# A change to a kernel

A Trainium2 kernel in Tile. Each change is traced through the code before it is run; then its result is given, and at the end why.

## The inputs

From the reference program:

~~~python
D_MODEL = 1024
BATCH = 1
SEQ = 1024
DEPTH = 2
DEC_BATCH = 8
DEC_SEQ = 16
PAST_LEN = 512
CHUNK = 64
HEAD_DIM = 64
Q_BLOCK = 128
H_A = 8
FORGET_BIAS_INIT = 3.0
H_B = 8
B_LEFT_CHUNKS = 8
B_REL_CLIP = 128
H_C = 16
HKV_C = 2
G_C = H_C // HKV_C
WINDOW = 128
C_LEFT_CHUNKS = WINDOW // CHUNK
T5_BUCKETS = 32
T5_MAX_DIST = 128
D_FF = -(-8 * D_MODEL // (3 * 256)) * 256
EPS = 1e-6
N_EVEN = (DEPTH + 1) // 2
N_ODD = DEPTH // 2
W_A = H_A * HEAD_DIM
W_B = H_B * HEAD_DIM
EVEN_IN = 3 * W_A + 3 * W_B + H_A
ODD_IN = (H_C + 2 * HKV_C) * HEAD_DIM
kernel_name = 'fox_chunkband_swa_sink_stream_step'
_drawn_inputs = setup_inputs
def setup_inputs(seed: int = 0) -> dict:
    key = jax.random.key(seed)
    ks = iter(jax.random.split(key, 32))
    def nrm(shape, scale=1.0):
        return jax.random.normal(next(ks), shape, jnp.float32) * scale
    lb = min(B_LEFT_CHUNKS * CHUNK, PAST_LEN)
    lc = min(C_LEFT_CHUNKS * CHUNK, PAST_LEN)
    return {
        'x_prompt': nrm((BATCH, SEQ, D_MODEL)),
        'x_sample': nrm((DEC_BATCH, DEC_SEQ, D_MODEL)),
        'cache_a_k': nrm((N_EVEN, DEC_BATCH, PAST_LEN, H_A, HEAD_DIM)),
        'cache_a_v': nrm((N_EVEN, DEC_BATCH, PAST_LEN, H_A, HEAD_DIM)),
        'cache_a_logf': jax.nn.log_sigmoid(FORGET_BIAS_INIT + nrm((N_EVEN, DEC_BATCH, PAST_LEN, H_A))),
        'cache_b_k': nrm((N_EVEN, DEC_BATCH, lb, H_B, HEAD_DIM)),
        'cache_b_v': nrm((N_EVEN, DEC_BATCH, lb, H_B, HEAD_DIM)),
        'cache_c_k': nrm((N_ODD, DEC_BATCH, lc, HKV_C, HEAD_DIM)),
        'cache_c_v': nrm((N_ODD, DEC_BATCH, lc, HKV_C, HEAD_DIM)),
        'norm_mix': 1.0 + nrm((DEPTH, D_MODEL), 0.05),
        'norm_ffn': 1.0 + nrm((DEPTH, D_MODEL), 0.05),
        'norm_final': 1.0 + nrm((D_MODEL,), 0.05),
        'w_in_even': nrm((N_EVEN, D_MODEL, EVEN_IN), D_MODEL ** -0.5),
        'b_forget': FORGET_BIAS_INIT + nrm((N_EVEN, H_A), 0.5),
        'rel_bias_b': nrm((N_EVEN, 2 * B_REL_CLIP + 1, H_B), 0.1),
        'w_out_even': nrm((N_EVEN, W_A + W_B, D_MODEL), (W_A + W_B) ** -0.5),
        'w_in_odd': nrm((N_ODD, D_MODEL, ODD_IN), D_MODEL ** -0.5),
        'sinks_c': nrm((N_ODD, H_C), 0.5),
        'w_out_odd': nrm((N_ODD, H_C * HEAD_DIM, D_MODEL), (H_C * HEAD_DIM) ** -0.5),
        't5_bias': nrm((T5_BUCKETS, H_C), 0.1),
        'w_ffn_in': nrm((DEPTH, D_MODEL, 2 * D_FF), D_MODEL ** -0.5),
        'w_ffn_out': nrm((DEPTH, D_FF, D_MODEL), D_FF ** -0.5),
    }
def setup_inputs(seed=0):
    import zlib
    import numpy as np
    out = dict(_drawn_inputs(seed))
    spreads = {}
    factors = {'rel_bias_b': 7.75, 'sinks_c': 8.0, 't5_bias': 5.037}
    for name, (base, spread) in spreads.items():
        noise = np.random.default_rng([zlib.crc32(name.encode()), seed]).standard_normal(out[name].shape)
        drawn = base * np.exp(spread * noise) if base else spread * noise
        out[name] = __import__('jax').numpy.asarray(drawn.astype(out[name].dtype))
    for name, factor in factors.items():
        out[name] = (out[name] * factor).astype(out[name].dtype)
    return out
~~~

## The kernel

This version passes the check below. Parts that the changes do not touch are left out, as marked.

~~~python
from contextlib import ExitStack
import numpy as np
import concourse.bacc as bacc
import concourse.bass as bass
import concourse.tile as tile
from concourse import bass_utils, mybir
from concourse._compat import with_exitstack
from concourse.masks import make_identity
F32 = mybir.dt.float32
F32R = mybir.dt.float32r
BF16 = mybir.dt.bfloat16
AF = mybir.ActivationFunctionType
# ... lines 13 to 15 left out
P = 128
D = 1024
KT = D // P
NP = 1024
NS = 128
T = NP + NS
CHUNKS = [(0, 384), (384, 768), (768, T)]
FIRST = [(0, 128), (128, 384), (384, 768), (768, T)]
HALF = T // 2
QW = HALF // 2
HD = 64
FF = 2816
NF = FF // P
PAST = 512
SK = PAST + 16
CK = 128 + 16
VW = 264
# ... lines 33 to 49 left out
def model(ctx: ExitStack, tc: tile.TileContext, I, O):
    nc = tc.nc
    V, A, G, S, E = nc.vector, nc.scalar, nc.gpsimd, nc.sync, nc.tensor
    cons = ctx.enter_context(tc.tile_pool(name="cons", bufs=1))
    dr = ctx.enter_context(tc.tile_pool(name="dr", bufs=1, space=DRAM))
    def sb(name, side="left"):
# ... lines 56 to 58 left out
    wp = ctx.enter_context(sb("w"))
# ... lines 60 to 76 left out
    qs = {k: dr.tile([8, P, NP], F32, name=f"qs_{k}") for k in "ab"}
    kh = {k: dr.tile([512, NP], F32, name=f"kh_{k}") for k in "ab"}
    kl = {k: dr.tile([512, NP], F32, name=f"kl_{k}") for k in "ab"}
    kh["c"] = dr.tile([P, NP], F32, name="kh_c")
    kl["c"] = dr.tile([P, NP], F32, name="kl_c")
    vs = {k: dr.tile([P, 8, 8, P], F32, name=f"vs_{k}") for k in "ab"}
    vs["c"] = dr.tile([P, 8, 2, P], F32, name="vs_c")
    qsm = {k: dr.tile([P, 4, NS], F32, name=f"qsm_{k}") for k in "ab"}
    ksm = {k: dr.tile([P, 4, NS], F32, name=f"ksm_{k}") for k in "ab"}
    vsm = {k: dr.tile([NS, 512], F32, name=f"vsm_{k}") for k in "ab"}
    qsm["c"] = dr.tile([16, HD, NS], F32, name="qsm_c")
    ksm["c"] = dr.tile([P, NS], F32, name="ksm_c")
    vsm["c"] = dr.tile([NS, P], F32, name="vsm_c")
    cpd = dr.tile([8, NP], F32, name="cpd")
    lsd = dr.tile([8, NS], F32, name="lsd")
    csd = dr.tile([64, SK], F32, name="csd")
    od = [dr.tile([KT, P, T], F32, name=f"od_{i}") for i in range(2)]
    xd = dr.tile([2, P, KT, HALF], F32, name="xd")
    hd = dr.tile([4, P, T], F32, name="hd")
    hds = dr.tile([NF // 2, 7, P, HALF], F32, name="hds")
    uid = [0]
    def nm(s):
        uid[0] += 1
        return f"{s}_{uid[0]}"
# ... lines 101 to 104 left out
    def load_constants():
        S.dma_start(gains, I["gains"])
        mraw = wp.tile([P, 4 * VW], F32, name="mraw", tag="wr", bufs=3)[:, :P + 16]
        S.dma_start(mraw, I["masks"])
        V.tensor_copy(maskb, mraw[:, :P])
        V.tensor_copy(mask16, mraw[:, P:])
        S.dma_start(bfg, I["bforget"])
        S.dma_start(nsink, I["sinks"])
        V.tensor_scalar(nsink, nsink, -1.0, None, ALU.mult)
    def raw_weights(src):
        n = int(np.prod(src.shape[1:]))
        raw = wp.tile([P, 4 * VW], F32, name=nm("wr"), tag="wr", bufs=3)
        S.dma_start(raw[:, :n], src)
        return raw[:, :n]
    def parts(raw, other=None, eng=G):
        op, bufs = other or (wp, 3)
        hl = op.tile([P, 2, D if other else 4 * VW], F32R, name=nm("wh"), tag="wh", bufs=bufs)
# ... lines 122 to 124 left out
    def weights(src, shape, other=None, eng=G):
        f = lambda t: t.rearrange("p (a b) -> p a b", b=shape[1])
        return tuple(f(t) for t in parts(raw_weights(src), other, eng))
    def passes(out, wts, acts, first=True, last=True, seen=False):
        n = len(wts)
        for i, ((wh_, wl_), (xh_, xl_)) in enumerate(zip(wts, acts)):
# ... lines 131 to 133 left out
    def add_square(pool, st, k, src, eng=G, tag="ta"):
# ... lines 135 to 141 left out
        if 0 < k < KT - 1:
            eng.tensor_tensor(st["acc"], st["acc"], sq, ALU.add)
# ... lines 144 to 147 left out
    def norm_rstd(pool, st):
# ... lines 149 to 151 left out
        A.activation(r0, o, AF.Sqrt, bias=eps, scale=1.0 / D)
        V.tensor_scalar(ms, o, 1.0 / D, eps, ALU.mult, ALU.add)
        V.reciprocal(r0, r0)
        V.tensor_tensor(ms, ms, r0, ALU.mult)
        V.scalar_tensor_tensor(ms, ms, -0.5, r0, ALU.mult, ALU.mult)
        st["rs"] = rs = tl("rs", "rs", 2)
        V.scalar_tensor_tensor(rs, ms, 1.5, r0, ALU.add, ALU.mult)
    def scaled(out, src, k, gi, rs):
        V.scalar_tensor_tensor(out, src, gains[:, gi, k:k + 1], rs, ALU.mult, ALU.mult)
# ... lines 161 to 178 left out
    def chunk_steps(src, act, get, finish, pieces, w=None):
        st = {"w": w} if w else {}
        def part(ci, g):
# ... lines 182 to 191 left out
            if g == pieces - 1:
                finish(st.pop(("o", ci)), c0, c1)
        return [[((c[3] - c[2]) * 10 // pieces, lambda ci=ci, g=g: part(ci, g)) for g in range(pieces)]
                for ci, c in enumerate(act)]
    def proj_q(src, act, pool, dst_heads, dst_sample, w=None):
        def finish(o, c0, c1):
            w = min(c1, NP) - c0
# ... lines 199 to 201 left out
            V.scalar_tensor_tensor(ql_[:, :w], o[:, :w], -SCALE, qh_[:, :w], ALU.mult, ALU.subtract)
            for r in range(2):
                S.dma_start(dst_heads[r][0:HD, c0:c0 + w], f32(qh_)[r * HD:(r + 1) * HD, :w])
                S.dma_start(dst_heads[r][HD:P, c0:c0 + w], f32(ql_)[r * HD:(r + 1) * HD, :w])
            if c1 > NP:
                qf = pool.tile([P, NS], F32, name=nm("qf"), tag="qf", bufs=1)
                A.activation(qf, o[:, w:w + NS], AF.Copy, scale=-SCALE)
                S.dma_start(dst_sample, qf)
        return chunk_steps(src, act, ps_any, finish, 1, w)
    def proj_qc(j, act, pool, tiles):
        def finish(o, c0, c1):
            if c0 == 0:
                tiles[j] = pool.tile([P, 2, NP], F32R, name=nm("q"), tag="q", bufs=2)
            w = min(c1, NP) - c0
            for r in range(2):
                a, b = slice(r * HD, (r + 1) * HD), slice((1 - r) * HD, (2 - r) * HD)
                hi = tiles[j][a, r, c0:c0 + w]
                A.activation(hi, o[a, :w], AF.Copy, scale=-SCALE)
                V.scalar_tensor_tensor(tiles[j][b, r, c0:c0 + w], o[a, :w], -SCALE, hi, ALU.mult, ALU.subtract)
            if c1 > NP:
                qf = pool.tile([P, NS], F32, name=nm("qf"), tag="qf", bufs=1)
                A.activation(qf, o[:, w:w + NS], AF.Copy, scale=-SCALE)
                S.dma_start(qsm["c"][2 * j:2 * j + 2], qf)
        return [s_ for l in chunk_steps(I["w_qc"][j], act, lambda: ps("m"), finish, 4) for s_ in l]
    def proj_k(src, act, pool, out, dst_hi, dst_lo, dst_sample):
        def finish(o, c0, c1):
            w = min(c1, NP) - c0
# ... lines 229 to 231 left out
            kh_ = pool.tile([P, c1 - c0], F32R, name=nm("khs"), tag="sth", bufs=2)
            kl_ = pool.tile([P, c1 - c0], F32R, name=nm("kls"), tag="stl", bufs=2)
            A.copy(kh_[:, :w], o[:, :w])
            V.tensor_tensor(kl_[:, :w], o[:, :w], kh_[:, :w], ALU.subtract)
            S.dma_start(dst_hi[:, c0:c0 + w], f32(kh_)[:, :w])
            S.dma_start(dst_lo[:, c0:c0 + w], f32(kl_)[:, :w])
            if c1 > NP:
                S.dma_start(dst_sample, kf[:, w:w + NS])
        return chunk_steps(src, act, ps_any, finish, 1)
    def proj_v(srcs, width, act, pool, nh, dst_out, dst_hl, dst_sample, gate=None):
# ... lines 242 to 244 left out
        nv = nh * HD
        for tt in range(T // P):
# ... lines 247 to 258 left out
            if gate is not None:
                V.tensor_tensor(gate[:, tt * 8:(tt + 1) * 8], o[:, 256:264], bfg, ALU.add)
            if tt < NP // P:
                vt = pool.tile([P, 4, P], F32R, name=nm("vt"), tag="vt", bufs=2)
                ov = o[:, :nv].rearrange("p (h d) -> p h d", d=HD)
                A.copy(vt[:, :nh, 0:HD], ov)
                V.tensor_tensor(vt[:, :nh, HD:P], ov, vt[:, :nh, 0:HD], ALU.subtract)
                S.dma_start(dst_hl(tt), f32(vt)[:, :nh, :])
            else:
                S.dma_start(dst_sample, vf[:, :nv])
    def proj_vt(src, act, pool, out, dst_hl, dst_sample):
        full = pool.tile([P, T], F32, name="vtf")
        done = [0]
        def finish(o, c0, c1):
# ... lines 273 to 275 left out
            while (done[0] + 1) * P <= c1:
# ... lines 277 to 280 left out
                if tt < NP // P:
                    vt = pool.tile([P, 2, P], F32R, name=nm("vt"), tag="vt", bufs=2)
                    ov = pt[:, c].rearrange("p (h d) -> p h d", d=HD)
                    A.copy(vt[:, :, 0:HD], ov)
                    V.tensor_tensor(vt[:, :, HD:P], ov, vt[:, :, 0:HD], ALU.subtract)
                    S.dma_start(dst_hl[:, tt], f32(vt))
                else:
                    vn = pool.tile([P, P], F32, name=nm("vn"), tag="vn", bufs=1)
                    A.copy(vn, pt[:, c])
                    S.dma_start(dst_sample, vn)
        return chunk_steps(src, act, ps_any, finish, 1)
    def softmax(pool, t, segs, n, mins):
        for i, (sp, c0, c1, bias) in enumerate(segs):
            init = mins[:, i - 1:i] if i else BIG
            V.tensor_tensor_reduce(t[:, c0:c1], sp, bias, 1.0, init, ALU.add, ALU.min, mins[:, i:i + 1])
        m = mins[:, len(segs) - 1:len(segs)]
        den = mins[:, 2:3]
        A.activation(t[:, :n], t[:, :n], AF.Exp, bias=m, scale=-1.0, accum_out=den)
        rd = mins[:, 3:4]
        V.reciprocal(rd, den)
        return rd
    def attn_load(pool, kind, h):
        q = pool.tile([P, NP], F32R, name=nm("q"), tag="q", bufs=2)
        kh_ = pool.tile([P, NP], F32R, name=nm("kh"), tag="kh", bufs=2)
        kl_ = pool.tile([P, NP], F32R, name=nm("kl"), tag="kl", bufs=2)
        v = pool.tile([P, 8, P], F32R, name=nm("v"), tag="v", bufs=2)
        S.dma_start(f32(q), qs[kind][h])
        for r in range(2):
            S.dma_start(f32(kh_)[r * HD:(r + 1) * HD], kh[kind][h * HD:(h + 1) * HD])
            S.dma_start(f32(kl_)[r * HD:(r + 1) * HD], kl[kind][h * HD:(h + 1) * HD])
        S.dma_start(f32(v), vs[kind][:, :, h, :])
        bt = pool.tile([P, NP], F32, name=nm("bt"), tag="bt", bufs=2)
        if kind == "a":
            S.dma_start(bt, cpd[h:h + 1, :].broadcast_to([P, NP]))
        else:
# ... lines 316 to 323 stand in the diff
            bias = pool.tile([P, NP], F32, name=nm("bq"), tag="bq", bufs=2)
            G.tensor_tensor(bias[:, :n], bt[:, :n], cqp[:, tq, h:h + 1].to_broadcast([P, n]),
# ... lines 326 to 332 stand in the diff
        for c0, c1 in split(n):
            sp = ps("s")
            w = c1 - c0
            k0 = kb0 * P + c0
            E.matmul(sp[:, :w], qt, kh_[:, k0:k0 + w], start=True, stop=False)
            dg = kind == "a" and c1 == n
            E.matmul(sp[:, :w], qt, kl_[:, k0:k0 + w], start=False, stop=not dg)
            if dg:
                E.matmul(sp[:, w - P:w], identb, maskb, start=False, stop=True)
            segs.append((sp[:, :w], c0, c1, bias[:, c0:c1]))
        un[tq] = kb0, t, softmax(pool, t, segs, n, mins)
    def transpose_step(pool, i, j, un):
        te, to = 2 * i, 2 * i + 1
        pt = ps("t")
        ph = pool.tile([P, 2, 256], F32R, name=nm("ph"), tag="ph", bufs=4)
        pl = pool.tile([P, 2, 256], F32R, name=nm("pl"), tag="pl", bufs=4)
        cols = []
        for jj in range(2):
            kb = un["b0"] + j + jj
            for s_, tq in ((0, to), (1, te)):
                kb0, tl, _ = un[tq]
                col = jj * 256 + s_ * P
                if kb0 <= kb <= tq:
                    cols.append(col)
                    E.transpose(pt[:, col:col + P], tl[:, (kb - kb0) * P:(kb - kb0 + 1) * P], ident)
                else:
                    for z in (ph, pl):
                        G.memset(f32(z)[:, jj, s_ * P:(s_ + 1) * P], 0.0)
        lo_, hi_ = cols[0], cols[-1] + P
        fh = ph.rearrange("p a b -> p (a b)")[:, lo_:hi_]
        fl = pl.rearrange("p a b -> p (a b)")[:, lo_:hi_]
# ... lines 364 to 371 stand in the diff
        ph, pl = un.pop(("p", j))
        for jj in range(2):
            vb = v[:, un["b0"] + j + jj, :]
            E.matmul(op[:, :256], vb, ph[:, jj, :], start=j + jj == 0, stop=False)
# ... lines 376 to 393 stand in the diff
        while any(p < len(l) for p, l in zip(pos, lists)):
            i = min((i for i, l in enumerate(lists) if pos[i] < len(l)),
                    key=lambda i: (done[i] + lists[i][pos[i]][0] / 2) / tot[i])
            out.append(lists[i][pos[i]])
            done[i] += out[-1][0]
            pos[i] += 1
        return out
    def run(steps):
# ... lines 402 to 419 stand in the diff
                    ts = [(4 * 109, lambda i=i, j=j, un=un: transpose_step(late["p"], i, j, un))
                          for j in range(0, nb, 2)]
                    vs_ = [(4 * 109, lambda kind=kind, h=h, i=i, j=j, nb=nb, un=un:
                            value_step(late["p"], kind, h, i, j, nb, un)) for j in range(0, nb, 2)]
                    ap.append((ts, vs_))
        vals = [z for _, v in ap for z in v]
        seq, n = [], 0
        for ts, _ in ap:
            seq.append([])
            for z in ts:
                seq[-1].append(z)
                if n > 1:
# ... lines 432 to 464 stand in the diff
                G.tensor_tensor(bias, bias, cqs[:, b:b + 1].to_broadcast([P, SK]), ALU.subtract)
                G.tensor_tensor(bias[:, PAST:], bias[:, PAST:], mask16, ALU.add)
# ... lines 467 to 472 stand in the diff
            for p in range(4):
                E.matmul(sp[p * 32:(p + 1) * 32], qbd[b % 2][:, p], un["kt"][:, p, c0:c1], start=True, stop=True)
            un["s"].append((sp, c0, c1, un["bias"][:, c0:c1]))
            if c == 1:
                un["t"] = t = pool.tile([P, SK], F32, name=nm("st"), tag="st", bufs=2)
                mins = pool.tile([P, 4], F32, name=nm("smins"), tag="mins", bufs=6)
                un["rd"] = softmax(pool, t, un["s"], SK, mins)
        def trans(un):
            un["p"] = pts = pool.tile([P, 5, P], F32, name=nm("spt"), tag="spt", bufs=1)
            pt = ps("t")
            for kb in range(4):
                E.transpose(pt[:, kb * P:(kb + 1) * P], un["t"][:, kb * P:(kb + 1) * P], ident)
            A.copy(pts[:, 0:4, :].rearrange("p a b -> p (a b)"), pt)
            un["o"] = pt = ps("o")
            E.transpose(pt[:16, 256:384], un["t"][:, PAST:SK], ident)
            A.copy(pts[:16, 4, :], pt[:16, 256:384])
        def values(un):
            op, pts = un["o"], un["p"]
            for kb in range(5):
                for p in range(4):
                    c = slice(p * 32, (p + 1) * 32)
                    lhs = pts[:, kb, c] if kb < 4 else pts[:16, 4, c]
                    rhs = un["vt"][:, kb, p * P:(p + 1) * P] if kb < 4 else un["vn"][:, p * P:(p + 1) * P]
                    E.matmul(op[c, :P], lhs, rhs, start=kb == 0, stop=kb == 4, skip_group_check=True)
            un["of"] = of = pool.tile([P, P], F32, name=nm("sof"), tag="sof", bufs=1)
            A.activation(of, op[:, :P], AF.Copy, scale=un["rd"])
        def turn(ki, b, un):
            if b == 0:
                st["o"] = pool.tile([P, 4, NS], F32, name=nm("osamp"), tag="osamp")
            osamp, op = st["o"], un["o"][:, P:2 * P]
            E.transpose(op, un["of"], ident)
            for r in range(2):
                src = op[r * HD:(r + 1) * HD].rearrange("p (a r t) -> p a r t", r=2, t=16)[:, :, r]
# ... lines 506 to 525 stand in the diff
        V.tensor_tensor_reduce(t[:, :n], sp, bias, 1.0, sk, ALU.add, ALU.min, m[:, 0:1])
        G.tensor_copy(t[:, n:n + 1], sk)
        A.activation(t[:, :n + 1], t[:, :n + 1], AF.Exp, bias=m[:, 0:1], scale=-1.0, accum_out=m[:, 1:2])
        V.reciprocal(m[:, 2:3], m[:, 1:2])
        if eng is A:
            A.activation(t[:, :n], t[:, :n], AF.Copy, scale=m[:, 2:3])
        elif eng is G:
            G.tensor_tensor(t[:, :n], t[:, :n], m[:, 2:3].to_broadcast([P, n]), ALU.mult)
        else:
            V.tensor_scalar(t[:, :n], t[:, :n], m[:, 2:3], None, ALU.mult)
        return t
    def c_scores(pool, j, t_, q, kh_, kl_, bt):
        nb = 1 if t_ == 0 else 2
        n = nb * P
        k0 = (t_ + 1 - nb) * P
        sp = ps("s")
        for r in range(2):
            qt = q[:, r, t_ * P:(t_ + 1) * P]
            so = sp[:, r * 256:r * 256 + n]
            E.matmul(so, qt, kh_[:, k0:k0 + n], start=r == 0, stop=False, skip_group_check=True)
            E.matmul(so, qt, kl_[:, k0:k0 + n], start=False, stop=True, skip_group_check=True)
        return [c_soft(pool, sp[:, r * 256:r * 256 + n], bt[:, r, 256 - n:], n,
# ... lines 548 to 561 left out
    def c_values(pool, j, t_, un):
# ... lines 563 to 569 left out
        tmp = pool.tile([HD, 256], F32, name=nm("ot"), tag="ot", bufs=1)
        if t_ % 2 == 0:
            pair["ob"] = pool.tile([HD, 2, 256], F32, name=nm("ob"), tag="ob", bufs=2)
        ob = pair["ob"]
        A.copy(tmp, op[HD:P, :256])
        split_r = lambda z: z.rearrange("p (r t) -> p r t", r=2)
        V.tensor_tensor(ob[:, :, t_ % 2 * P:(t_ % 2 + 1) * P], split_r(op[0:HD, :256]), split_r(tmp), ALU.add)
        if t_ % 2:
            for r in range(2):
                S.dma_start(od[1][j, r * HD:(r + 1) * HD, (t_ - 1) * P:(t_ + 1) * P], ob[:, r])
    def c_steps(pool, qt):
        sc, ap = [], []
        ld = {}
        def load(j):
            kv = j // 4
            if j % 4 == 0:
                kh_ = pool.tile([P, NP], F32R, name=nm("kh"), tag="kh", bufs=1)
                kl_ = pool.tile([P, NP], F32R, name=nm("kl"), tag="kl", bufs=1)
                v = pool.tile([P, 8, P], F32R, name=nm("v"), tag="v", bufs=1)
                for r in range(2):
                    S.dma_start(f32(kh_)[r * HD:(r + 1) * HD], kh["c"][kv * HD:(kv + 1) * HD])
                    S.dma_start(f32(kl_)[r * HD:(r + 1) * HD], kl["c"][kv * HD:(kv + 1) * HD])
                S.dma_start(f32(v), vs["c"][:, :, kv, :])
                ld["kv", kv] = kh_, kl_, v
            bt = pool.tile([P, 2, 256], F32, name=nm("bt"), tag="bt", bufs=2)
            S.dma_start(bt, I["bias_c"][2 * j:2 * j + 2].rearrange("r p k -> p r k"))
            G.tensor_scalar(bt, bt, -1.0, 1.0, ALU.mult, ALU.mult)
            ld[j] = qt[j], bt
        def scores(j, t_, un):
            q, bt = ld[j]
            kh_, kl_, un["v"] = ld["kv", j // 4]
            un["t"] = c_scores(pool, j, t_, q, kh_, kl_, bt)
        for j in range(8):
            for t_ in range(8):
                un = {}
                nb = 1 if t_ == 0 else 2
                s_ = [(0, lambda j=j: load(j))] if t_ == 0 else []
                sc.append(s_ + [(nb * 214, lambda j=j, t_=t_, un=un: scores(j, t_, un))])
                ap.append([(nb * 218, lambda t_=t_, un=un: c_transpose(pool, t_, un)),
                           (nb * 218, lambda j=j, t_=t_, un=un: c_values(pool, j, t_, un))])
        out = [sc[0], sc[1]]
        for u in range(len(ap)):
            out.append(sc[u + 2] if u + 2 < len(ap) else [])
            out.append(ap[u][:1])
            if u:
                out.append(ap[u - 1][1:])
        out.append(ap[-1][1:])
        return out
    def c_sample_steps(pool):
        def ld(shape, src, name):
# ... lines 620 to 622 left out
        st = {}
        def head():
            st["q"] = qa = pool.tile([P, 8, NS], F32, name="qa_c")
            for kv in range(2):
                S.dma_start(qa[kv * HD:(kv + 1) * HD], qsm["c"][kv * 8:(kv + 1) * 8].rearrange("g d t -> d g t"))
            st["b"] = bs = ld([P, 2, CK], I["bias_cs"], "bs_c")
            G.tensor_scalar(bs, bs, -1.0, 1.0, ALU.mult, ALU.mult)
            st["s"] = sk = ld([P, 2], I["sinks_s"], "sk_c")
            V.tensor_scalar(sk, sk, -1.0, None, ALU.mult)
            st["o"] = pool.tile([P, 8, NS], F32, name="osamp_c")
        def load(b, un):
            cols = slice(b * 16, (b + 1) * 16)
            un["kt"] = kt = pool.tile([P, CK], F32, name=nm("kt_c"), tag="kt_c", bufs=2)
            un["vt"] = vt = pool.tile([P, P], F32, name=nm("vt_c"), tag="vt_c", bufs=2)
            un["vn"] = vn = pool.tile([16, P], F32, name=nm("vn_c"), tag="vn_c", bufs=2)
            S.dma_start(kt[:, :P], I["cache_c_kt"][b])
            S.dma_start(kt[:, P:], ksm["c"][:, cols])
            S.dma_start(vt, I["cache_c_v"][b])
            S.dma_start(vn, vsm["c"][cols, :])
        def scores(b, kv, un):
            rows = slice(kv * HD, (kv + 1) * HD)
            qb = pool.tile([P, P], F32, name=nm("qb"), tag="qb", bufs=2)
            G.tensor_copy(qb[rows].rearrange("p (g t) -> p g t", t=16),
                          st["q"][rows, :, b * 16:(b + 1) * 16])
            sp = ps("s")
            E.matmul(sp[:, :CK], qb[rows], un["kt"][rows], start=True, stop=True)
            un["t", kv] = c_soft(pool, sp[:, :CK], st["b"][:, kv], CK, st["s"][:, kv:kv + 1], A, 4)
        def values(b, kv, un):
            rows = slice(kv * HD, (kv + 1) * HD)
# ... lines 652 to 659 left out
            E.matmul(op[rows, :P], un["vt"][:, rows], pts[:, 0], start=True, stop=False)
            E.matmul(op[rows, :P], un["vn"][:, rows], pts[:16, 1], start=False, stop=True)
            A.copy(st["o"][rows, :, b * 16:(b + 1) * 16], op[rows, :P].rearrange("p (g t) -> p g t", t=16))
        def tail():
            for kv in range(2):
                for r in range(2):
                    S.dma_start(od[1][kv * 4:(kv + 1) * 4, r * HD:(r + 1) * HD, NP:].rearrange("k d t -> d k t"),
                                st["o"][kv * HD:(kv + 1) * HD, r::2, :])
        sc, ap = [], []
        for b in range(8):
            un = {}
            sc.append([(0, lambda b=b, un=un: load(b, un))] +
                      [(250, lambda b=b, kv=kv, un=un: scores(b, kv, un)) for kv in range(2)])
            ap.append([(650, lambda b=b, kv=kv, un=un: values(b, kv, un)) for kv in range(2)])
        out = [(0, head)] + sc[0]
        for b in range(8):
            out += (sc[b + 1] if b < 7 else []) + ap[b]
# ... lines 677 to 688 left out
    def out_load(pool, o_scr, q, at):
        hl = [[page(at + 2 * p + i) for i in range(2)] for p in range(2)]
# ... lines 691 to 695 left out
    def out_proj(w_src, acts, pool, wpool, sums):
        seq = list(range(KT))
        ring = seq[KEEP:]
        for q in range(3):
            ring = ring[1:] + ring[:1]
            seq += ring[:3] + list(range(KEEP)) + ring[3:]
        have, todo = {}, [(n, seq[n]) for n in range(KT)] + [(KT * q + 3, seq[KT * q + 7]) for q in range(1, 4)]
        def step(n):
            i, j = n // KT, seq[n]
            q = QS[i]
            while todo and todo[0][0] <= n + (2 if n < KT else 0):
                j_ = todo.pop(0)[1]
# ... lines 708 to 713 left out
            V.tensor_tensor(xq(q, j), xq(q, j), o[:, :QW], ALU.add)
# ... lines 715 to 721 left out
    def b_second(pool, gi, st, b, q, k, names):
# ... lines 723 to 739 left out
        if "t4" in names:
            hi, lo = part("b21")
            G.tensor_tensor(t2, hi, t2, ALU.subtract)
            V.tensor_tensor(t2, t2, lo, ALU.add)
            split2(*part("t4"), t2, G)
    class GateUp:
# ... lines 746 to 754 left out
        def load(self, i):
            f, g = self.pairs[i]
            st = self.sts[i] = {}
            src = I["w_ffn_in"][self.layer]
            st["raw"] = ra, _ = [raw_weights(src[f + j, g]) for j in range(2)]
            hi, lo = parts(ra, None, V if i == 0 else V if i == 1 else G)
            st["a11"], st["a12"] = (hi, lo, 0), (hi, lo, 512)
        def sums(self, i, part):
# ... lines 763 to 765 left out
            if part == 0:
                sa = None if i == 0 else x_tile(1, 0, (D,))
                s1, s2 = (a21, a11) if i == 0 else (sa[:, :512], sa[:, 512:])
                V.tensor_tensor(s1, a21, a22, ALU.add)
# ... lines 770 to 772 left out
                else:
                    hl = wp.tile([P, 2, 4 * VW], F32R, name=nm("wh"), tag="wh", bufs=3)
# ... lines 775 to 786 left out
        def last_sum(self, i):
            st = self.sts[i]
            a22 = st.pop("raw")[1][:, 512:]
# ... lines 790 to 802 left out
        def keep(self, i, n, fn, qs=(0, 1)):
            f, g = self.pairs[i]
            fo, half = {"c11": (0, 0), "c12": (0, 1), "c21": (1, 0), "c22": (1, 1)}[n]
            for q in qs:
                if not g:
                    place, at = {"c11": (2, 0), "c12": (2, 2), "c22": (3 if i else 2, 0), "c21": (3, 2)}[n]
                    if i == 0 and n == "c11":
                        t = self.pool.tile([P, QW], F32, name=nm("sg"), tag="ta", bufs=3)
                    else:
                        if self.kept.get(place, (None,))[0] != i:
                            self.kept[place] = i, x_tile(1, place, (4, QW))
                        t = self.kept[place][1][:, at + q]
                    self.sts[i][n, q] = t
                    A.activation(t, fn(q, t), AF.Silu)
                elif f // 2 in PLAIN:
                    t = self.pool.tile([P, QW], F32, name=nm("hd"), tag="ta", bufs=3)
                    V.tensor_tensor(t, fn(q, t), self.sts[i - 1][n, q], ALU.mult)
                    c0 = half * HALF + q * QW
                    A.dma_start(hd[2 * PLAIN.index(f // 2) + fo, :, c0:c0 + QW], t)
                else:
                    tag, bufs = {"c11": ("acc", 2), "c22": ("tb", 2), "c21": ("rs", 2),
                                 "c12": ("ta", 3)}[n]
                    t = self.pool.tile([P, QW], F32, name=nm("hd"), tag=tag, bufs=bufs)
                    V.tensor_tensor(t, fn(q, t), self.sts[i - 1][n, q], ALU.mult)
                    self.hidden(i, n, q, t)
        def hidden(self, i, n, q, t):
# ... lines 829 to 835 left out
            c11, c21, c22 = (hs.pop(("h" + z, q)) for z in ("c11", "c21", "c22"))
# ... lines 837 to 854 left out
        def back(self, i, qs=(0, 1)):
            st = self.sts[i]
            def plus(n):
                for q in qs:
                    st[n, q] = self.pool.tile([P, QW], F32, name=nm(n), tag="tw", bufs=4)
                    V.tensor_tensor(st[n, q], st["p1", q], st["x", q][:, :QW], ALU.add)
            def added(a, bank):
                def fn(q, t):
                    V.tensor_tensor(t, st[a, q], st[bank, q][:, :QW], ALU.add)
# ... lines 864 to 874 left out
            def four():
# ... lines 876 to 879 left out
                if self.pairs[i][1]:
                    self.sts.pop(i - 1)
                    self.sts.pop(i)
            return [(5880, one), (2940, two), (0, three), (5880, four)]
        def rest(self):
            n = len(self.pairs)
            for i in range(n):
                if i > 1:
                    run(self.front(i))
                if i + 2 < n:
                    self.load(i + 2)
# ... lines 891 to 902 left out
    def down(layer, name, last):
        wb = ExitStack()
        pb = wb.enter_context(sb(name + "wb"))
        src = I["w_ffn_out"][layer]
# ... lines 907 to 912 left out
        def prep(f, ops, eng):
            w = weights(src[2 * PLAIN[f // 2] + f % 2], (KT, P), None, eng)
            raw = staged(hd[f], (T,))
            hi, lo = (page(f % 2 + n, (T,)) for n in (0, 2))
            split2(hi, lo, raw, eng)
            ops.append((w, (hi, lo)))
        def step(ops, q, j, hook=None):
# ... lines 920 to 923 left out
            V.tensor_tensor(xq(q, j), xq(q, j), o[:, :QW], ALU.add)
# ... lines 925 to 931 left out
        def prep_a(st, n, k):
# ... lines 933 to 937 left out
            if n == "t1":
                G.tensor_tensor(z, a21, a22, ALU.add)
# ... lines 940 to 947 left out
            if i == 0:
                ap[1:] = [wp.tile([P, 2, 4 * VW], F32R, name=nm("wh"), tag="wh", bufs=3)]
            if i < 2:
                hi, lo = (ap[1][:, z, 512 * i:512 * (i + 1)] for z in range(2))
            else:
                t = wp.tile([P, 4 * VW], F32R, name=nm("wr"), tag="wr", bufs=3)
# ... lines 954 to 963 left out
        def product(st, n, j, q):
# ... lines 965 to 971 left out
            for z in {"b11": (x11, u), "t1": (x12, x22), "t2": (u,), "t3": (x21, x22), "t4": (x21,),
# ... lines 973 to 975 left out
                else:
                    V.tensor_tensor(z, z, o, ALU.add)
        def combine(j, q):
            for z in (xq(2 + q, j), xq(q, j + 4), xq(2 + q, j + 4)):
                G.tensor_tensor(z, z, us[q][:, j], ALU.add)
# ... lines 981 to 984 left out
        for i, g in enumerate(GROUPS):
            st = {"pairs": g, "first": i == 0}
            for n in ORDER:
                l = [(1, lambda st=st, r=r: group_load(st, r)) for r in range(2)] if n == ORDER[0] else []
                for k in range(len(g)):
                    l.append((1, lambda st=st, n=n, k=k: prep_b(st, n, k)))
                    l.append((1, lambda st=st, n=n, k=k: prep_a(st, n, k)))
                preps.append(l)
# ... lines 993 to 997 left out
                work.append(w)
        preps.append([(1, lambda f=f: prep(f, finals, V)) for f in (2, 3)])
        run(merge([(1, lambda q=q, j=j: step(firsts, q, j)) for q in range(4) for j in range(KT)], preps[0]))
        for w, l in zip(work, preps[1:]):
# ... lines 1002 to 1007 left out
    def block_tail(li, o_scr, w_src, last, beside=None):
# ... lines 1009 to 1011 left out
        tmp, ws = ExitStack(), ExitStack()
        pages[:] = [pgs[i].enter_context(sb(f"{name}g{i}", "right")) for i in range(2)]
        pt = tmp.enter_context(sb(name + "t"))
        b, sums, acts, loads = {}, [{} for _ in range(4)], [], []
        def load(q):
            l, a = out_load(pt, o_scr, QS[q], 4 * q)
            acts.append(a)
            return l
# ... lines 1020 to 1037 left out
        run(load(0))
        with sb(name + "s", "right") as pool:
            other = beside(pool) if beside else []
            run(merge(steps[0], load(1) + load(2), other[:len(other) // 2]))
# ... lines 1042 to 1045 left out
        pages.append(pgs[2].enter_context(sb(name + "g2", "right")))
        run(steps[2][:1])
        add_up(sums[2])
        run(merge(steps[2][1:], load(3)))
# ... lines 1050 to 1055 left out
        gu.load(0)
        first_norm(1)
        second_norm(0, {"t3": (-4, -3), "b22": (-2, -1)}, ("t3", "b22"))
        gu.load(1)
        ws.close()
        pages.append(pgs[3].enter_context(sb(name + "g3", "right")))
# ... lines 1062 to 1069 left out
        second_norm(1, {n: (12 + i + 2 * (i > 3), 13 + i + 2 * (i > 3)) for i, n in zip(range(0, 10, 2), TS)})
# ... lines 1071 to 1073 left out
        tmp.close()
# ... lines 1075 to 1094 left out
    def unit(ki, p, pool, w=None):
        kind = "ab"[ki]
        if p < 4:
            return proj_q(I["w_q"][ki * 4 + p], act, pool, [qs[kind][2 * p], qs[kind][2 * p + 1]],
                          qsm[kind][:, p, :], w)
        p -= 4
        return proj_k(I["w_k"][ki * 4 + p], act, pool, O[f"{kind}_kt"][p * P:(p + 1) * P],
                      kh[kind][p * P:(p + 1) * P], kl[kind][p * P:(p + 1) * P], ksm[kind][:, p, :])
    flat = lambda ls: [s_ for l in ls for s_ in l]
    def in_proj(ki, pool, units):
        kind = "ab"[ki]
        for p in units:
            if p < 8:
                run(flat(unit(ki, p, pool)))
# ... lines 1109 to 1111 left out
            src = [I["w_vg"][j] if first else I["w_v"][ki * 2 + u, j] for j in range(2)]
            proj_v(src, VW if first else 256, act, pool, 4, O[f"{kind}_v"][:, u * 256:(u + 1) * 256],
                   lambda tt: vs[kind][:, tt, u * 4:(u + 1) * 4, :],
                   vsm[kind][:, u * 256:(u + 1) * 256], gate if first else None)
    gate = pin.tile([P, 72], F32, name="gate")
    with sb("px0", "right") as px:
        table(AF.Sqrt)
        first, pre, post = [], [], []
        for ci, (c0, c1) in enumerate(FIRST):
            xc = px.tile([P, KT, c1 - c0], F32, name=nm("xc"), tag=f"xc{ci}", bufs=1)
            for k in range(0, KT, 2):
                S.dma_start(xc[:, k:k + 2], I["x"][:, k:k + 2, c0:c1])
            if ci == 0:
                load_constants()
            for p in ((0,), (1, 2), (), ())[ci]:
                first.append(unit(0, p, pin, weights(I["w_q"][p], (KT, P), None, G)))
# ... lines 1128 to 1136 left out
            if ci < 1:
                pre.append([(1, lambda k=k, square=square: square(k)) for k in range(KT)] + one_norm[1:2])
            else:
                pre.append([(1, lambda k=k, st=st, xc=xc: add_square(px, st, k, xc[:, k], V, "sq")) for k in range(KT)]
                           + one_norm[:2])
            post.append(one_norm[2:])
# ... lines 1143 to 1148 left out
    forget(nc, pin, nm, ps, gate, ident, ones, I, O, cpd, lsd, csd, cqp, cqs)
# ... lines 1150 to 1167 left out
    with sb("samp", "right") as pa:
        nbs = pa.tile([P, SK], F32, name="nbs")
        S.dma_start(nbs, I["bias_bs"])
        G.tensor_scalar(nbs, nbs, -1.0, 1.0, ALU.mult, ALU.mult)
# ... lines 1172 to 1175 left out
        ld = x_load(lambda h, i: I["x"][:, 2 * i:2 * i + 2, h * HALF:(h + 1) * HALF])
        run(merge(flat(pr[2:]), sample_steps(pa, qbd, nbs), ld))
# ... lines 1178 to 1185 left out
    block_tail(0, od[0], I["w_out"][0], last0)
    with sb("pin1", "right") as pin:
        first = [proj_k(I["w_kc"], act, pin, O["c_kt"], kh["c"], kl["c"], ksm["c"]),
                 proj_vt(I["w_vc"], act, pin, O["c_vt"], vs["c"], vsm["c"])]
# ... lines 1190 to 1211 left out
    block_tail(1, od[1], I["w_out"][1], last1, c_sample_steps)
    xst.close()
def forget(nc, pool, nm, ps, z, ident, ones, I, O, cpd, lsd, csd, cqp, cqs):
    V, A, S, E = nc.vector, nc.scalar, nc.sync, nc.tensor
    tl = lambda s: pool.tile([P, 72], F32, name=s)
    nz, na, e, w, lw, rw, lf = (tl(s) for s in ("nz", "na", "ez", "wz", "lw", "rw", "lf"))
    V.tensor_scalar(nz, z, -1.0, None, ALU.mult)
    V.tensor_tensor(na, z, nz, ALU.min)
    A.activation(e, na, AF.Exp)
    V.tensor_scalar(w, e, 1.0, None, ALU.add)
    A.activation(lw, w, AF.Ln)
    V.reciprocal(rw, w)
    V.tensor_scalar(w, w, -1.0, None, ALU.add)
    V.tensor_tensor(w, e, w, ALU.subtract)
    V.tensor_tensor(w, w, rw, ALU.mult)
    V.tensor_tensor(lw, lw, w, ALU.add)
# ... lines 1228 to 1236 left out
    ct = pool.tile([8, NP], F32, name="ct")
    V.tensor_tensor_scan(ct, ones[:8, 0:1].to_broadcast([8, NP]), lt[:, :NP], 0.0, ALU.mult, ALU.add)
    S.dma_start(cpd, ct)
    S.dma_start(lsd, lt[:, NP:])
# ... lines 1241 to 1244 left out
    ls = pool.tile([64, SK], F32, name="ls")
    cs = pool.tile([64, SK], F32, name="cs")
    S.dma_start(ls[:, :PAST], I["cache_logf"])
    for b in range(8):
        S.dma_start(ls[b * 8:(b + 1) * 8, PAST:], lsd[:, b * 16:(b + 1) * 16])
    V.tensor_tensor_scan(cs, ones[:64, 0:1].to_broadcast([64, SK]), ls, 0.0, ALU.mult, ALU.add)
    S.dma_start(csd, cs)
    for h in range(8):
        src = csd[0:1, :]
        src = bass.AP(src.tensor, src.offset + h * SK + PAST, [[1, 16], [8 * SK, 8]])
# ... lines 1255 to 1259 left out
def layout(inp):
# ... lines 1261 to 1263 left out
    x = np.concatenate([f("x_prompt")[0], f("x_sample").reshape(NS, D)], 0)
# ... lines 1265 to 1274 left out
    def tiles(w):
# ... lines 1276 to 1282 left out
    a["w_q"] = tiles(np.concatenate([qa, qb], 1))
    a["w_k"] = tiles(np.concatenate([ka, kb], 1))
# ... lines 1285 to 1321 left out
def kernel(**inputs):
    nc = bacc.Bacc("TRN2", target_bir_lowering=False, num_devices=1)
    arrays = layout(inputs)
    I = {k: nc.dram_tensor(k, v.shape, F32, kind="ExternalInput").ap() for k, v in arrays.items()}
# ... lines 1326 to 1340 left out
~~~

## The check

Each version is built for the chip and then run in the instruction-level simulator with its race detector on. The run must end, and the outputs must be finite and agree with the reference within bounds. A version can fail by a data race, a semaphore race, a deadlock, NaN or inf, wrong values, a read of memory that it has not written, or a refusal by the build. The simulator fills memory that was never written with NaN and refuses most reads of bytes that still belong to an earlier tile. Tile gives a tile its slot at its first write; tiles of one tag take their slots in the order in which the code first writes them, while other ready work may be reordered; a deadlock over slots is found when the kernel is built.

## Change 1, to the kernel above

~~~diff
--- before.py
+++ after.py
@@ -316,8 +316,9 @@
             S.dma_start(bt[:, :640], I["bias_b"][h])
             G.tensor_scalar(bt[:, :640], bt[:, :640], -1.0, 1.0, ALU.mult, ALU.mult)
         return q, kh_, kl_, v, bt
+    tiles = [0]
     def score_step(pool, kind, h, tq, un):
-        q, kh_, kl_, v, bt = un["ins"]
+        q, kh_, kl_, v, bt = un["hd"]["ins"]
         kb0 = 0 if kind == "a" else max(0, tq - 4)
         n = (tq + 1 - kb0) * P
         if kind == "a":
@@ -326,7 +327,9 @@
                             ALU.subtract)
         else:
             bias = bt[:, 640 - n:640]
-        t = pool.tile([P, NP], F32, name=nm("t"), tag="t", bufs=6)
+        tiles[0] += 1
+        t = (wp.tile([P, 4 * VW], F32, name=nm("t"), tag="wr", bufs=3) if tiles[0] > 4 and tiles[0] % 2 else
+             pool.tile([P, NP], F32, name=nm("t"), tag="t", bufs=4))[:, :NP]
         mins = pool.tile([P, 4], F32, name=nm("mins"), tag="mins", bufs=8)
         segs = []
         qt = q[:, tq * P:(tq + 1) * P]
@@ -364,8 +367,12 @@
         A.copy(fh, pt[:, lo_:hi_])
         V.tensor_tensor(fl, pt[:, lo_:hi_], fh, ALU.subtract)
         un["p", j] = ph, pl
+    stores = []
+    def flush(left=0):
+        while len(stores) > left:
+            stores.pop(0)()
     def value_step(pool, kind, h, i, j, nb, un):
-        v = un["ins"][3]
+        v = un["hd"]["ins"][3]
         if j == 0:
             un["o"] = ps("m")
         op = un["o"]
@@ -376,18 +383,24 @@
             E.matmul(op[:, :256], vb, pl[:, jj, :], start=False, stop=j + jj == nb - 1)
         if j + 2 < nb:
             return
+        flush()
         te, to = 2 * i, 2 * i + 1
         for c, tq in ((256, to), (384, te)):
             E.matmul(op[HD:P, c:c + P], un[tq][2].to_broadcast([P, HD]), ident, start=True, stop=True,
                      skip_group_check=True)
         tmp = pool.tile([HD, 512], F32, name=nm("ot"), tag="ot", bufs=2)
-        ob = pool.tile([HD, 256], F32, name=nm("ob"), tag="ob", bufs=2)
+        if i % 2 == 0:
+            un["hd"]["ob"] = pool.tile([HD, 512], F32, name=nm("ob"), tag="ob", bufs=2)
+        ob = un["hd"]["ob"]
         A.copy(tmp, op[HD:P, :])
-        V.tensor_tensor(ob, op[0:HD, :256], tmp[:, :256], ALU.add)
-        G.tensor_tensor(ob, ob, tmp[:, 256:], ALU.mult)
+        dst = ob[:, i % 2 * 256:(i % 2 + 1) * 256].rearrange("p (s t) -> p s t", s=2)
+        V.tensor_tensor(tmp[:, :256], op[0:HD, :256], tmp[:, :256], ALU.add)
+        for s_ in range(2):
+            G.tensor_tensor(dst[:, s_], tmp[:, (1 - s_) * P:(2 - s_) * P], tmp[:, (3 - s_) * P:(4 - s_) * P], ALU.mult)
+        if i % 2 == 0:
+            return
         dst = od[0][(0 if kind == "a" else 4) + h // 2, (h % 2) * HD:(h % 2 + 1) * HD]
-        S.dma_start(dst[:, to * P:(to + 1) * P], ob[:, 0:P])
-        S.dma_start(dst[:, te * P:(te + 1) * P], ob[:, P:256])
+        stores.append(lambda: S.dma_start(dst[:, (i - 1) * 256:(i + 1) * 256], ob))
     def merge(*lists):
         tot = [max(sum(c for c, _ in l), 1) for l in lists]
         pos, done, out = [0] * len(lists), [0.0] * len(lists), []
@@ -402,18 +415,18 @@
         for _, f in steps:
             f()
     def prompt_steps(pool, late, kinds="ab"):
-        sc, ap = [], []
+        sc0, sc, ap = [], [], []
         for kind in kinds:
             for h in range(8):
                 hd = {}
                 for i in range(4):
-                    un = {"b0": 0 if kind == "a" else max(0, 2 * i - 4)}
+                    un = {"b0": 0 if kind == "a" else max(0, 2 * i - 4), "hd": hd}
                     nb = 2 * i + 2 - un["b0"]
-                    def load(kind=kind, h=h, un=un, hd=hd):
-                        if not hd:
-                            hd["ins"] = attn_load(pool, kind, h)
-                        un["ins"] = hd["ins"]
-                    sc.append([(0, load)] + [
+                    def load(kind=kind, h=h, hd=hd):
+                        hd["ins"] = attn_load(pool, kind, h)
+                    if i == 0:
+                        (sc[-1] if sc else sc0).insert(0, (0, load))
+                    sc.append([
                         (min(tq + 1, 5 if kind == "b" else 8) * 107,
                          lambda kind=kind, h=h, tq=tq, un=un: score_step(pool, kind, h, tq, un))
                         for tq in (2 * i, 2 * i + 1)])
@@ -432,33 +445,29 @@
                     seq[-1].append(vals[n - 2])
                 n += 1
         seq[-1] += vals[-2:]
-        out = [sc[0] + sc[1]]
+        seq[-1].append((0, flush))
+        out = [sc0 + sc[0] + sc[1]]
         for u in range(len(ap)):
             out.append(merge(sc[u + 2] if u + 2 < len(ap) else [], seq[u]))
         return out
     def sample_steps(pool, qbd, nbs):
         st = {}
-        def head(ki, kind):
-            st["q"] = pool.tile([P, 4, NS], F32, name=nm("qall"), tag="qall")
-            st["k"] = pool.tile([P, 4, NS], F32, name=nm("kall"), tag="kall")
-            S.dma_start(st["q"], qsm[kind])
-            S.dma_start(st["k"], ksm[kind])
+        def head(kind, hd):
+            for z, src in (("q", qsm), ("k", ksm)):
+                hd[z] = pool.tile([P, 4, NS], F32, name=nm(z + "all"), tag=z + "all")
+                S.dma_start(hd[z], src[kind])
         def load(kind, b, un):
             cols = slice(b * 16, (b + 1) * 16)
-            place = [(pool, n, 1) if b % 2 else (wp, "wh", 3) for n in ("skt", "svt")]
-            un["kt"], un["vt"] = kt, vt = [
-                p_.tile([P, 8 * VW], F32, name=nm(n), tag=n, bufs=z)[:, :4 * w].rearrange("p (a b) -> p a b", b=w)
-                for (p_, n, z), w in zip(place, (SK, 512))]
-            un["vn"] = vn = pool.tile([16, 512], F32, name=nm("svn"), tag="svn", bufs=1)
+            un["kt"] = kt = pool.tile([P, 4, SK], F32, name=nm("skt"), tag="skt", bufs=2)
+            un["vt"] = wp.tile([P, 8 * VW], F32, name=nm("svt"), tag="wh", bufs=3)[:, :2048].rearrange(
+                "p (a b) -> p a b", b=512)
             S.dma_start(kt[:, :, :PAST], I[f"cache_{kind}_kt"][b])
-            G.tensor_copy(kt[:, :, PAST:], st["k"][:, :, cols])
-            S.dma_start(vt, I[f"cache_{kind}_v"][b])
-            S.dma_start(vn, vsm[kind][cols, :])
+            G.tensor_copy(kt[:, :, PAST:], un["h"]["k"][:, :, cols])
             for r in range(2):
                 G.tensor_copy(qbd[b % 2][r * HD:(r + 1) * HD, :, r * 16:(r + 1) * 16],
-                              st["q"][r * HD:(r + 1) * HD, :, cols])
+                              un["h"]["q"][r * HD:(r + 1) * HD, :, cols])
             if kind == "a":
-                un["bias"] = bias = pool.tile([P, SK], F32, name=nm("sbi"), tag="sbi", bufs=1)
+                un["bias"] = bias = pool.tile([P, SK], F32, name=nm("sbi"), tag="sbi", bufs=2)
                 src = csd[b * 8:(b + 1) * 8, :]
                 src = bass.AP(src.tensor, src.offset, [[SK, 8], [0, 16], [1, SK]])
                 S.dma_start(bias, src)
@@ -467,6 +476,10 @@
             else:
                 un["bias"] = nbs
             un["s"] = []
+        def load_v(kind, b, un):
+            un["vn"] = vn = pool.tile([16, 512], F32, name=nm("svn"), tag="svn", bufs=2)
+            S.dma_start(un["vt"], I[f"cache_{kind}_v"][b])
+            S.dma_start(vn, vsm[kind][b * 16:(b + 1) * 16, :])
         def scores(kind, b, c, un):
             c0, c1 = ((0, 264), (264, SK))[c]
             sp = ps("s")[:, :c1 - c0]
@@ -506,20 +519,23 @@
                 A.copy(osamp[r * HD:(r + 1) * HD, :, b * 16:(b + 1) * 16], src)
             if b == 7:
                 S.dma_start(od[0][ki * 4:(ki + 1) * 4, :, NP:].rearrange("k p t -> p k t"), osamp)
-        sc, ap = [], []
+        ld, lv, sc, ap = [], [], [], []
         for ki, kind in enumerate("ab"):
+            hd = {}
             for b in range(8):
-                un = {}
-                l = [(0, lambda ki=ki, kind=kind: head(ki, kind))] if b == 0 else []
-                l.append((0, lambda kind=kind, b=b, un=un: load(kind, b, un)))
-                l += [(530, lambda kind=kind, b=b, c=c, un=un: scores(kind, b, c, un)) for c in range(2)]
-                sc.append(l)
+                un = {"h": hd}
+                l = [(0, lambda kind=kind, hd=hd: head(kind, hd))] if b == 0 else []
+                ld.append(l + [(0, lambda kind=kind, b=b, un=un: load(kind, b, un))])
+                lv.append((0, lambda kind=kind, b=b, un=un: load_v(kind, b, un)))
+                sc.append([(530, lambda kind=kind, b=b, c=c, un=un: scores(kind, b, c, un)) for c in range(2)])
                 ap.append([(545, lambda un=un: trans(un)), (1700, lambda un=un: values(un)),
                            (107, lambda ki=ki, b=b, un=un: turn(ki, b, un))])
-        out = [sc[0]]
+        at = lambda z, u: z[u] if u < len(z) else []
+        out = ld[0] + lv[:1] + sc[0] + ld[1]
         for u in range(len(ap)):
-            out += [sc[u + 1] if u + 1 < len(ap) else [], ap[u]]
-        return [s_ for l in out for s_ in l]
+            l = at(sc, u + 1)
+            out += l[:1] + lv[u + 1:u + 2] + l[1:] + ap[u][:1] + at(ld, u + 2) + ap[u][1:]
+        return out
     def c_soft(pool, sp, bias, n, sk, eng, bufs):
         t = pool.tile([P, 257], F32, name=nm("t"), tag="t", bufs=bufs)
         m = pool.tile([P, 4], F32, name=nm("mins"), tag="mins", bufs=6)
~~~

### Trace

1. Hunks in order.
- `score_step`: inputs now come from `un["hd"]["ins"]`. Score tile `t` comes from tag `wr` (3 slots) on every odd count above 4, otherwise from tag `t`, whose bufs go from 6 to 4.
- `stores`/`flush` are added. `value_step` keeps `ob` as [64,512] over two units, changes the combine, and delays one store to `od[0]`.
- `prompt_steps`: the load of a head moves to the front of the preceding unit's score list, and a final `flush` is added.
- `sample_steps`: `qall`/`kall` go into a per-kind dict; `skt` has 2 bufs, `svt` always uses `wh`, `sbi` and `svn` have 2 bufs; V loading is split into `load_v`, and the order list is rebuilt.

2. Which counts reach `wr`? Each unit makes two tiles. Units 0 and 1 take counts 1 to 4, all tag `t`. Unit 2 takes 5 (`wr`) and 6 (`t`), unit 3 takes 7 and 8, and so on: one of each per unit. The `wr` tile is 4*264 = 1056 columns, cut by `[:, :NP]` to 1024, so the largest `n`, 1024, fits. The type is F32, as the transpose with `ident` had before.

3. Do three `wr` slots suffice? The output list merges `sc[u+2]` with `seq[u]`, where `seq[u]` holds the transposes of unit u, the last readers of its tiles. During step u the live units are u, u+1 and u+2. At u=3, tile 11 wants a slot; 5 belonged to unit 2 and was read in `seq[2]`, so 7, 9 and 11 fill three slots. A late trip, u=40, has the same count. The wait always points to earlier code.

4. Do four `t` slots suffice at the start? Tile 6 is the fifth of the tag. In step 0, `sc[2]` costs 5*107=535 and 642, total 1177, against one transpose of 436. Merge keys are 0.227 for tile 5, 0.5 for the transpose and 0.727 for tile 6. The transpose of unit 0 is emitted before tile 6, so both slots of unit 0 are free by then. Tile 8 takes the other, and tile 10 follows `seq[1]`. The steady state needs three of four.

5. Could weight tiles on `wr` interleave with score tiles and close a cycle? The call that can be seen beside the attention is `run(merge(flat(pr[2:]), sample_steps(...), ld))`; `sample_steps` takes no `wr`. `x_load` and the place where `pr[1]` runs are left out. In `pr[1]`, tile 5 is read only by `seq[2]`. A raw-weight tile placed after it needs one of the other two slots, and its release hangs on its split. Nothing printed shows those slots exhausted.

6. The early head load. Head 2 is loaded at the front of `sc[7]`, merged with `seq[5]`. For kind a, head 0 has 1+2+3+4 = 10 value steps. With `vals[n - 2]`, value 9 is emitted at n=11, the first position of `seq[5]`, so possibly after the load. The DMA into `v` of head 2 must then wait for that value matmul on head 0's slot. Does that matmul need anything behind the load? It uses `un["o"]` already opened, `ph`/`pl` from transpose 9, and head 0's `v`. The scores of head 2 need `q` and `kh`, whose old tiles were last read in head 0's scores. Ready work may pass the waiting DMA, so no circle forms. Tag `bt` has two slots, and head 0's is finished with.

7. Who writes `hd["ins"]` before use? Head 0's load is in `sc0`, first in `out`. For head 1, `sc[-1]` is `sc[3]`, emitted before `sc[4]`. The first kind b head attaches to kind a's last unit. The lambda binds `kind`, `h` and `hd`, so no late binding goes wrong. `un["hd"]` is the same dict in `score_step` and `value_step`.

8. The combine. In `op`, columns 0:128 are `to`, 128:256 `te`; reciprocals are 256:384 `to`, 384:512 `te`. For `s_=0` the multiply takes `tmp[:, 128:256]` and `tmp[:, 384:512]`, both `te`, into the lower half. For `s_=1` it takes 0:128 and 256:384, both `to`. The order is ascending in time. The Vector add has one PSUM input and overwrites `tmp` element for element; GpSimd touches only SBUF, which the PSUM page of the Trainium skill requires.

9. The store. Unit i=0 fills `ob` 0:256, i=1 fills 256:512, and the lambda writes columns 0:512; for i=3 it writes 512:1024. `i`, `dst` and `ob` are locals of that call, and `dst` already holds the `od[0]` view when the lambda is made. `flush()` at the next unit's end emits the store before the third `ob` is requested. The last is emitted by `(0, flush)` after all values, before `block_tail` reads `od[0]`.

10. Sample order, u=0: `ld[0]`, `load_v` 0, scores 0, `ld[1]`; then score 1 c=0, `load_v` 1, score 1 c=1, trans 0, `ld[2]`, values 0, turn 0. `ld[2]` rewrites `qbd[0]` and takes the `skt` and `sbi` slots of b=0, whose scores and softmax are earlier. `load_v` 1 runs with b=0's `svt`/`svn` live: two of three, two of two. At u=14 `ld` and at u=15 `sc` are empty through `at`.

11. Does a tile get read unwritten? `un["vt"]` is only requested in `load`; its first write is `load_v`, before `values` of the same b. The view [:, :2048] as 4 by 512 matches `cache_v`'s old view. `vn` is written whole, 16 by 512. `kt` is filled by the DMA to 512 and the copy to 528.

12. Kind switch: `ld[8]` is emitted at u=6, after `ld[7]` at u=5, the last reader of kind a's `qall`/`kall`. `osamp` for kind b is made in `turn` of u=8, after kind a's store at u=7. Both tags can be reused by waits on earlier code.

13. Do the shared PSUM tags close a circle? A prompt score bank held for want of a `t` or `wr` slot could block sample scores, then `ps("t")`. Steps 3 and 4 show each such slot freed by a transpose earlier in code, so that chain lacks its first link.

14. Space per partition: `t` gives back 2*4096 = 8192 bytes. `ob` adds 2048, `svn` 2048, `sbi` 2112, together 6208. The second `skt` replaces the pool's `svt`, 8448 each. The net is a fall of 1984, though the split over pools is not printed.

15. Weighing: no printed line leads to a fault. The riskiest access is the score tile on the shared `wr` tag, closed by `merge(sc[u + 2] ..., seq[u])`, which keeps at most three live. Residual doubt lies in the left-out region round `pr[1]`. The forecast is that it passes.

Verdict before the run: it passes the check (chance of passing: 82 in 100).

### Result

The version passed the check.

## Why change 1 passed

A near version produced NaN or inf:

~~~text
NonfiniteError: od_0_108 has 18432 nan elements, 25%
~~~

From that version to this one:

~~~diff
--- before.py
+++ after.py
@@ -369,4 +369,7 @@
         un["p", j] = ph, pl
     stores = []
+    def flush(left=0):
+        while len(stores) > left:
+            stores.pop(0)()
     def value_step(pool, kind, h, i, j, nb, un):
         v = un["hd"]["ins"][3]
@@ -381,6 +384,5 @@
         if j + 2 < nb:
             return
-        while stores:
-            stores.pop()()
+        flush()
         te, to = 2 * i, 2 * i + 1
         for c, tq in ((256, to), (384, te)):
@@ -444,4 +446,5 @@
                 n += 1
         seq[-1] += vals[-2:]
+        seq[-1].append((0, flush))
         out = [sc0 + sc[0] + sc[1]]
         for u in range(len(ap)):
~~~

Each store to `od[0]` from `value_step` is now held back; the sample store in `turn` is not. `stores.append(lambda: ...)` runs at an odd unit, and the DMA is emitted only when a later unit reaches `flush()`. The last unit has no later one, so `seq[-1].append((0, flush))`, placed behind `seq[-1] += vals[-2:]`, must emit its store.

The near version lacks that line. Its last pair, for kind b and head 7, leaves rows 64 to 127 of tile 7 unwritten in columns 512 to 1023.

The message counts 18432 NaN, 25%. One quarter of the columns is `QW` = 288, and 64*288 = 18432. The total is 73728 = 2*128*288, likely a load of two tiles over columns 576 to 863, which lie wholly in the gap. The load's own lines are left out.

Changing `stores.pop()` to `stores.pop(0)` alters nothing here, because at most one store is pending.

The rule comes from the message and the stated check: memory never written is NaN. On a chip the missing store would leave stale or arbitrary values there (not run).

Slots hold as well. Three `wr` score tiles are live at most, and the transposes that free the slots precede the requests.

The trace in hindsight. The forecast was right. Step 9 decided it: it names the final `(0, flush)` after all values and the read of `od[0]` that follows, which is what the near version lacks. Step 15 ranks the `wr` tile as riskiest instead.

Step 6 is false in "the first position of `seq[5]`". Value 9 is the second entry, behind the transpose of n=11. The load has key 0 and precedes both, so the order is certain; the conclusion stands.

The other counts hold: 0.227, 0.5 and 0.727, and a net fall of 1984 bytes. Step 5 rested on left-out lines and step 13 on an argument without counts. The pass settles both for this build.

To carry over. When a change defers a store until a later step emits it, check that the last deferred store is emitted after the last append and before the buffer's first reader.
